# A change to a kernel

A Trainium2 kernel in raw Bass. Each change is traced through the code before it is run; then its result is given, and at the end why.

## The inputs

From the reference program:

~~~python
D_MODEL = 2048
BATCH = 1
SEQ = 128
DEPTH = 1
DEC_BATCH = 1
DEC_SEQ = 512
PAST_LEN = 128
GRID_W = 64
DN_HEADS = 8
DN_DK = 128
DN_DV = 128
DN_CONV = 5
ML_HEADS = 4
ML_DK = 128
ML_DV = 256
CHUNK = 64
N_EXPERTS = 16
EC_CAPACITY = 2
D_EXPERT = 1024
N_MOD = 6
EPS = 1e-6
DN_QK = DN_HEADS * DN_DK
DN_V = DN_HEADS * DN_DV
ML_QK = ML_HEADS * ML_DK
ML_V = ML_HEADS * ML_DV
DN_CONV_CH = 2 * DN_QK + DN_V
IN_SIZES = (DN_QK, DN_QK, DN_V, DN_V, 2 * DN_HEADS, 2 * DN_HEADS,
            ML_QK, ML_QK, ML_V, ML_V, 2 * ML_HEADS, 2 * ML_HEADS,
            D_MODEL, D_MODEL)
D_IN = sum(IN_SIZES)
kernel_name = 'hybrid_deltanet_mlstm_ec_diffusion_step'
_drawn_inputs = setup_inputs
def setup_inputs(seed: int = 0) -> dict:
    key = jax.random.key(seed)
    ks = iter(jax.random.split(key, 40))
    f32 = jnp.float32
    D = D_MODEL
    def nrm(shape, scale):
        return jax.random.normal(next(ks), shape, f32) * scale
    def gain(shape):
        return 1.0 + nrm(shape, 0.02)
    dt = jnp.exp(jax.random.uniform(next(ks), (DEPTH, 2, DN_HEADS), f32, -6.9, -2.3))
    a_init = jax.random.uniform(next(ks), (DEPTH, 2, DN_HEADS), f32, 1.0, 16.0)
    f_bias = jax.random.uniform(next(ks), (DEPTH, 2, ML_HEADS), f32, 3.0, 6.0)
    return {
        'x_prompt': nrm((BATCH, SEQ, D), 1.0),
        'x_sample': nrm((DEC_BATCH, DEC_SEQ, D), 1.0),
        'state_dn': nrm((DEC_BATCH, DEPTH, 2, DN_HEADS, DN_DK, DN_DV), 0.1),
        'state_ml_c': nrm((DEC_BATCH, DEPTH, 2, ML_HEADS, ML_DK, ML_DV), 0.1),
        'state_ml_n': nrm((DEC_BATCH, DEPTH, 2, ML_HEADS, ML_DK), 0.1),
        'state_ml_m': nrm((DEC_BATCH, DEPTH, 2, ML_HEADS), 0.5),
        'c': nrm((DEC_BATCH, D), 1.0),
        'c_ctx': nrm((D,), 1.0),
        'w_mod': nrm((DEPTH, D, N_MOD * D), 0.5 * D ** -0.5),
        'b_mod': nrm((DEPTH, N_MOD * D), 0.02),
        'pre1_gain': gain((DEPTH, D)),
        'w_in': nrm((DEPTH, D, D_IN), D ** -0.5),
        'b_in': nrm((DEPTH, D_IN), 0.02),
        'dn_conv_w': nrm((DEPTH, DN_CONV, DN_CONV_CH), DN_CONV ** -0.5),
        'dn_a_log': jnp.log(a_init),
        'dn_dt_bias': dt + jnp.log(-jnp.expm1(-dt)),
        'dn_onorm': gain((DEPTH, DN_DV)),
        'ml_i_bias': nrm((DEPTH, 2, ML_HEADS), 0.1),
        'ml_f_bias': f_bias,
        'ml_onorm': gain((DEPTH, ML_HEADS, ML_DV)),
        'w_up_a': nrm((DEPTH, DN_V, D), DN_V ** -0.5),
        'w_up_b': nrm((DEPTH, ML_V, D), ML_V ** -0.5),
        'w_out': nrm((DEPTH, D, D), D ** -0.5),
        'post1_gain': gain((DEPTH, D)),
        'pre2_gain': gain((DEPTH, D)),
        'w_router': nrm((DEPTH, D, N_EXPERTS), D ** -0.5),
        'w_gate': nrm((DEPTH, N_EXPERTS, D, D_EXPERT), D ** -0.5),
        'w_up': nrm((DEPTH, N_EXPERTS, D, D_EXPERT), D ** -0.5),
        'w_down': nrm((DEPTH, N_EXPERTS, D_EXPERT, D), D_EXPERT ** -0.5),
        'post2_gain': gain((DEPTH, D)),
    }
def setup_inputs(seed=0):
    import zlib
    import numpy as np
    out = dict(_drawn_inputs(seed))
    spreads = {}
    factors = {'state_ml_c': 2.963,
     'state_ml_n': 4.22,
     'state_ml_m': 2.889,
     'ml_onorm': 4.866,
     'post1_gain': 3.479,
     'post2_gain': 8.0}
    for name, (base, spread) in spreads.items():
        noise = np.random.default_rng([zlib.crc32(name.encode()), seed]).standard_normal(out[name].shape)
        drawn = base * np.exp(spread * noise) if base else spread * noise
        out[name] = jnp.asarray(drawn.astype(out[name].dtype))
    for name, factor in factors.items():
        out[name] = (out[name] * factor).astype(out[name].dtype)
    return out
~~~

## The kernel

This version passes the check below. Parts that the changes do not touch are left out, as marked.

~~~python
from contextlib import ExitStack
import numpy as np
import concourse.bass as bass
from concourse import mybir
ALU = mybir.AluOpType
ACT = mybir.ActivationFunctionType
F32 = mybir.dt.float32
F32R = mybir.dt.float32r
BF16 = mybir.dt.bfloat16
U32 = mybir.dt.uint32
AX = mybir.AxisListType
P = 128
# ... lines 13 to 17 left out
GRID_W = 64
# ... lines 19 to 55 left out
class Bank:
    def __init__(self, tensor, filled, emptied, names):
        self.t, self.filled, self.emptied = tensor, filled, emptied
        self.before = {name: n for n, name in enumerate(names)}
    def wait_free(self, eng, step, fill):
        wait(eng, self.emptied, self.before[step, fill])
    def wait_filled(self, eng, step, fill):
        wait(eng, self.filled, self.before[step, fill] + 1)
    def wait_emptied(self, eng, step, fill):
        wait(eng, self.emptied, self.before[step, fill] + 1)
# ... lines 66 to 69 left out
        self.sem = sem
# ... lines 71 to 79 left out
def h4(ap):
    return ap.rearrange("p (h n) -> p h n", h=4)
# ... lines 82 to 85 left out
def rows_of_columns(pe, k, bank, columns4, d):
    for h in range(4):
        pe.matmul(bank[:, h * P:(h + 1) * P], columns4[:, h:h + 1].to_broadcast([P, P]), k.ident, start=(h == 0),
                  stop=False, is_transpose=True, skip_group_check=True)
    return pe.matmul(h4(bank[:]), k.ident_bf[:], all_heads(k.neg_bf[:, d, :]), start=False, stop=True,
# ... lines 91 to 95 left out
MOD_GROUPS = 6
# ... lines 97 to 127 left out
def phase_front(nc, k):
# ... lines 129 to 132 left out
    with ExitStack() as mem:
# ... lines 134 to 179 left out
        CUT = CHUNKS[0][1] - NP_TOK
# ... lines 181 to 203 left out
        bank = [[k.bank[2 * b], k.bank[2 * b + 1]] for b in range(2)]
# ... lines 205 to 218 left out
        with nc.Block() as block:
# ... lines 220 to 265 left out
            def _(pool):
# ... lines 267 to 272 left out
                for n in range(N_TILES - 2):
# ... lines 274 to 276 left out
                    elif n < T_MLQ:
                        pool.wait_ge(s["silu"], n + 2)
                    elif n < PAIR_TILE:
                        pool.wait_ge(s["evac"], n + 4)
                    elif n % 2 == 0:
# ... lines 282 to 293 left out
            def _(pe):
# ... lines 295 to 311 left out
                def turn_mod(g):
# ... lines 313 to 315 left out
                    for u in range(4):
                        mm = pe.transpose(mod_turn(g)[:, u * P:(u + 1) * P], rows[:, u * P:(u + 1) * P], k.ident)
                    mm.then_inc(s["mod_turned"], 1)
                def turn_x(kk):
                    if kk >= 2:
                        pe.wait_ge(s["h_affine"], kk - 1)
                    for t in range(TT):
                        out = x_prompt[kk % 2][:, 0:P] if t == 0 else x_sample[kk % 2][:, (t - 1) * P:t * P]
                        mm = pe.transpose(out, x_tok[:, t, kk * P:(kk + 1) * P], k.ident)
# ... lines 325 to 393 left out
                for o in range(QK_TILES + 1, N_CLASSIC):
# ... lines 395 to 397 left out
                    if o == T_MLQ + 1:
                        pe.wait_ge(s["gates_read"], 1)
                        pe.wait_ge(s["mod_stored"], 2)
                        for t in range(TT):
                            mm = pe.transpose(k.bank[6][:, t * 48:(t + 1) * 48], gm[:, t * P:(t + 1) * P],
                                              k.ident[0:48, 0:48])
                        mm.then_inc(s["gates_turned"], 1)
                for p in range(N_PAIRS):
# ... lines 406 to 427 left out
                    if p == VECTOR_PAIR + 1:
                        pe.wait_ge(s["vec_ready"], 1)
                        pe.transpose(k.bank[4][:, 0:P], k.vec[:].rearrange("p v c k -> p (v c k)"), k.ident
# ... lines 431 to 444 left out
            def _(act):
# ... lines 446 to 460 left out
                def copy_mod(g):
                    act.wait_ge(s["mod_used"], KT * (g + 1))
                    wait(act, s["mod_turned"], g)
                    for j in range(4):
                        cp = act.activation(rows[32 * j:32 * j + 2, :], mod_sum(g)[32 * j:32 * j + 2, :], ACT.Copy)
# ... lines 466 to 475 left out
                def high(o):
                    place = FRONT_PLACE["win", o]
                    wait_landed(act, place)
                    act.activation(w_hi[1 - o % 2][:].rearrange("p k n -> p (k n)"), ring[place % FRONT_SLOTS][:],
                                   ACT.Copy).then_inc(s["win_high"], 1)
# ... lines 481 to 526 left out
                def to_columns(out, banks, b, r0=0, r1=P):
                    out = out[r0:r1, NP_TOK:T].rearrange("p (c r) -> p r c", r=ROWS)
                    cut = CUT // GRID_W
                    for dst, src in ((out[:, 0:cut, :], banks[0][r0:r1, P:P + CUT]),
                                     (out[:, cut:ROWS, :], banks[1][r0:r1, 0:NS_TOK - CUT])):
# ... lines 532 to 543 left out
                def s_high(i, out, src):
                    act.wait_ge(s["s_sum"], i + 1)
                    act.activation(out, src, ACT.Copy).then_inc(s["s_high"], 1)
                def part_high(p, j):
# ... lines 548 to 554 left out
                    act.activation(part_hi[m % HI_SLOTS][:], part(p, j)[:], ACT.Copy).then_inc(s["part_high"], 1)
# ... lines 556 to 571 left out
                for p in range(N_PAIRS):
# ... lines 573 to 575 left out
                    act.activation(u2[:], bank_a[:, 0:HALF_T], ACT.Copy)
# ... lines 577 to 599 left out
            def _(dve):
# ... lines 601 to 696 left out
                def t_sum(p, j):
# ... lines 698 to 702 left out
                    elif j == T3:
                        dve.wait_ge(s["b22_in"], 16 * (p + 1))
                        combine(out, part(p, B22)[:], b12[:], ALU.subtract).then_inc(s["t_sum"], 1)
                    elif j == T2:
# ... lines 707 to 750 left out
                for p in range(N_PAIRS):
                    na, nb = PAIR_TILE + 2 * p, PAIR_TILE + 2 * p + 1
                    turned = na < T_MLQ + PERM_TILES
                    cut = CUT // GRID_W
# ... lines 755 to 767 left out
                    c21, c22 = ((columns_of(ob[b][:], cut, ROWS) if turned else ob[b][:, HALF_T:T]) for b in range(2))
# ... lines 769 to 793 left out
                    if turned:
                        dve.tensor_tensor(ob[0][:, 0:P], ob[0][:, 0:P], bank_a[:, 0:P], ALU.add)
                        c11 = columns_of(ob[0][:], 0, cut)
# ... lines 797 to 810 left out
                    if turned:
                        add_out(ob[1][:, 0:P], bank_d[:, 0:P], bias(nb), u2[:, 0:P])
                        made = add_out(columns_of(ob[1][:], 0, cut), grid(bank_d[:, P:HALF_T]), bias(nb),
# ... lines 814 to 824 left out
A_FILLS = [["kT", "G", "KK", *first] + [f"{x}{s}" for s in LEVELS[1:]] + ["XTend", "KS", "P", "O"]
           for x, first in (("Y", ["XY1"]), ("XT", []))]
FIRST_STEP, LAST_STEP = 0, TT - 1
FRESH = ("kT", "vT", "KK", "QK")
KEEP_V1, KEEP_KK1, KEEP_QK1, KEEP_V2, KEEP_QK2 = range(5)
def dn_left_out(q):
    return {FIRST_STEP: ("QS", "KS", *(FRESH if q % 2 else ())), 3: FRESH, LAST_STEP: (*FRESH, "S")}
B_FILLS = [["vT", "QK"] + [f"XY{s}" for s in LEVELS[1:]] + ["QS", "S"], ["vT", "QK", "QS", "S"]]
EARLY_HEADS = (3, 4)
def a_names(q):
    names = in_steps(A_FILLS[q % 2], dn_left_out(q))
    for step in EARLY_HEADS:
# ... lines 837 to 839 left out
def columns(ap, s, other, heads=P):
    if s == P // 2:
        return bass.AP(ap.tensor, ap.offset + (s if other else 0), [list(ap.ap[0]), [heads, 4], [1, s]])
    pair = [s, 2] if other else [3 * s, 2]
    return bass.AP(ap.tensor, ap.offset + (s if other else 0),
                   [list(ap.ap[0]), [heads, 4], [4 * s, P // (4 * s)], pair, [1, s]])
def phase_deltanet(nc, k):
    with ExitStack() as mem:
# ... lines 848 to 850 left out
            return [sb(f"{name}{q}", [P, 4, P]) for q in range(4)]
        staged = [sb(f"dn_staged{d}", [P, 24, P]) for d in range(2)]
        ktok, vtok, DT, sc = (quads(n) for n in ("ktok", "vtok", "decayT", "scoresT"))
        XT, KK, vn, vs = (quads(n) for n in ("XT", "keys_keys", "vnew", "vweighted"))
        NT = [sb(f"LT{p}", [P, 2, 4, P]) for p in range(2)]
        E, O = ([[sb(f"X_{n}{p}_{b}", [P, 4, P]) for b in range(2)] for p in range(2)] for n in ("even", "odd"))
        Y = [sb(f"Y{p}", [P, 4, P]) for p in range(2)]
        strip = [[sb(f"LT_level{s}_{p}", [P, 4, P]) for s in LEVELS] for p in range(2)]
        S = [[sb(f"S{'ps'[x]}{q}", [P, 4, P]) for q in range(4)] for x in range(2)]
        A = [Bank(k.bank[q], k.sem(f"dnA_filled{q}"), k.sem(f"dnA_emptied{q}"), a_names(q)) for q in range(4)]
        B = [Bank(k.bank[4 + q], k.sem(f"dnB_filled{q}"), k.sem(f"dnB_emptied{q}"), in_steps(B_FILLS[q % 2], dn_left_out(q))) for q in range(4)]
        landed = [k.sem(f"dn_landed{d}") for d in range(2)]
        v_landed = [k.sem(f"dn_v_landed{d}") for d in range(2)]
        used = [k.sem(f"dn_stage_used{d}") for d in range(2)]
        zeroed, state_in, prompt_done, state_out = (k.sem(n) for n in ("dn_zeroed", "dn_state_in", "dn_prompt_done",
                                                                       "dn_state_out"))
        QUADS = [(q, q % 2, 4 * (q // 2)) for q in range(4)]
        x24, e24, l24, gg = (mem.enter_context(nc.sbuf_tensor(n, [P, TT, 24], F32)) for n in (
            "gate_x", "gate_e", "gate_l", "gate_gg"))
# ... lines 870 to 875 stand in the diff
        spilled, v_back, kk_back, qk_back = (k.sem("dn_" + n) for n in ("spilled", "v_back", "kk_back", "qk_back"))
        SPILLED = {1: 16 * 12, 2: 16 * 20}
        def keys_of(step, q):
            return (q - q % 2, q, q, q ^ 1, q)[step]
        def tile_at(step, d):
            return step if d == 0 or step == 0 else TT - step
        def values_of(step, q):
            return q - q % 2 if step == FIRST_STEP else q
        def cut(eng, p, n):
            s = LEVELS[n]
            both = NT[p][:]
            lower_upper = bass.AP(both.tensor, both.offset, [list(both.ap[0]), [P, 4], [2 * s, P // (2 * s)],
                                                             [4 * P + s, 2], [1, s]])
            cells = dict(b=P // (2 * s), two=2)
            mask = k.level(n).rearrange("p (b two s) -> p b two s", **cells).unsqueeze(1)
            return eng.tensor_tensor(strip[p][n][:].rearrange("p h (b two s) -> p h b two s", **cells), lower_upper,
                                     mask.to_broadcast([P, 4, P // (2 * s), 2, s]), ALU.mult)
        def steps(eng, body):
            for step in range(TT):
                body(step, (step, (TT - step) % TT), min(step, 1))
        with nc.Block() as block:
            @block.sync
            def _(sp):
# ... lines 899 to 928 left out
                for q in range(4):
                    A[q].wait_emptied(sp, 1, "KK")
                    keep(KEEP_KK1, q, KK)
# ... lines 932 to 946 left out
                for q in range(4):
                    A[q].wait_filled(sp, 2, "O")
                    bring(KEEP_QK2, q, vn, qk_back)
                for p in range(2):
                    sp.wait_ge(LT_made[p], 4)
                for q in range(4):
                    bring(KEEP_KK1, q, KK, kk_back)
# ... lines 954 to 956 left out
                    bring(KEEP_V1, q, vtok, v_back)
                for q in range(4):
                    A[q].wait_filled(sp, 3, "O")
                    bring(KEEP_QK1, q, vn, qk_back)
                sp.wait_ge(k.rows_out, 16)
                sp.wait_ge(k.last_stored, 32)
                sp.wait_ge(prompt_done, 4)
                for q, d, h0 in QUADS:
                    sp.dma_start(k.o_sdn[d, h0:h0 + 4].rearrange("h p n -> p h n"), S[0][q][:]
                                 ).then_inc(state_out, 16)
                sp.wait_ge(state_out, 64)
            @block.gpsimd
            def _(pool):
                pool.memset(k.o_dn[:], 0.0)
                for q in range(4):
                    pool.memset(S[0][q][:], 0.0)
                pool.drain().then_inc(zeroed, 1)
                def strips_of(step, tiles, _):
# ... lines 975 to 981 stand in the diff
            def _(pe):
                def fill(bank, step, name, args, width=P):
                    bank.wait_free(pe, step, name)
                    for h in range(4):
                        terms = args(h)
                        for n, (lhs, rhs) in enumerate(terms):
                            mm = pe.matmul(bank.t[:, h * width:(h + 1) * width], lhs, rhs, start=(n == 0),
                                           stop=(n == len(terms) - 1))
                    mm.then_inc(bank.filled, 1)
                def turn(bank, step, name, src):
                    bank.wait_free(pe, step, name)
                    for h in range(4):
                        mm = pe.transpose(bank.t[:, h * P:(h + 1) * P], src(h), k.ident)
                    mm.then_inc(bank.filled, 1)
                def wait_rows(step, d, arrived):
                    pe.wait_ge(arrived[0 if step == FIRST_STEP else d], 16 if step == FIRST_STEP else 16 * (step + 1 - d))
                def queries_state(step, q, d, h0, x):
                    fill(B[q], step, "QS", lambda h: [(staged[d][:, h0 + h, :], S[x][q][:, h, :])])
# ... lines 1000 to 1004 left out
                def body(step, tiles, x):
                    read = (staged[0], staged[0]) if step == FIRST_STEP else staged
# ... lines 1007 to 1012 left out
                        turn(B[q], step, "vT", lambda h: read[d][:, 16 + h0 + h, :])
                    if step == FIRST_STEP:
                        pe.wait_ge(bf, 3)
                    if step not in EARLY_HEADS:
                        decay_rows(step)
                    for q, d, h0 in fresh:
                        fill(A[q], step, "KK", lambda h: [(kh(h), kh(h))])
                    for q, d, h0 in fresh:
                        fill(B[q], step, "QK", lambda h: [(kh(h), read[d][:, h0 + h, :])])
                    for p in range(2):
                        pe.wait_ge(first_strip[p], step + 1)
                        turn(A[2 * p], step, "XY1", lambda h: strip[p][0][:, h, :])
                    if not fresh:
                        for q, d, h0 in QUADS[1::2]:
                            wait_rows(step, d, landed)
                            queries_state(step, q, d, h0, x)
                    for n, s in enumerate(LEVELS[1:], 1):
                        c = (n + 1) % 2
                        for p in range(2):
# ... lines 1032 to 1037 stand in the diff
                            turn(A[2 * p + 1], step, f"XT{s}", lambda h: O[p][c][:, h, :])
                        for p in range(2):
                            A[2 * p].wait_emptied(pe, step, f"Y{s}")
                            A[2 * p + 1].wait_emptied(pe, step, f"XT{s}")
                            fill(B[2 * p], step, f"XY{s}", lambda h: [(XT[2 * p][:, h, :], Y[p][:, h, :])])
                    for q, d, h0 in QUADS:
                        p = q // 2
                        pe.wait_ge(even_ready[p], step * 7 + 7) if d == 0 else B[2 * p].wait_emptied(pe, step, "XY64")
                        pe.wait_ge(carried[p], step * 6 + 6)
                        turn(A[q], step, "XTend", lambda h: (E, O)[d][p][0][:, h, :])
                    if step + 1 in EARLY_HEADS:
                        decay_rows(step + 1)
                    pe.wait_ge(zeroed, 1) if x == 0 else pe.wait_ge(state_in, 64)
                    if step > FIRST_STEP:
                        for q, d, h0 in QUADS:
                            if fresh or d == 0:
                                queries_state(step, q, d, h0, x)
                            fill(A[q], step, "KS", lambda h: [(staged[d][:, 8 + h0 + h, :], S[x][q][:, h, :])])
                    for q, d, h0 in QUADS:
                        if step > FIRST_STEP:
# ... lines 1058 to 1064 left out
                    for q, d, h0 in QUADS:
                        fill(A[q], step, "O", lambda h: [(sc[q][:, h, :], vn[q][:, h, :])])
                        if step < LAST_STEP:
                            keys = ktok[keys_of(step, q)]
                            fill(B[q], step, "S", lambda h: [(keys[:, h, :], vs[q][:, h, :])])
# ... lines 1070 to 1076 left out
            def _(act):
# ... lines 1078 to 1085 left out
                act.activation(k.eG[:], k.G[:], ACT.Exp)
                act.activation(k.wS[:], k.wS[:], ACT.Exp)
                act.activation(k.eT[:], k.g_tot[:], ACT.Exp)
                act.drain().then_inc(ba, 1)
                def decays(step):
                    for q, d, h0 in QUADS:
                        A[q].wait_filled(act, step, "G")
                        for h in range(4):
                            c = d * 8 + h0 + h
                            ex = act.activation(DT[q][:, h, :], A[q].t[:, h * P:(h + 1) * P], ACT.Exp,
                                                bias=col(k.nG[:], tile_at(step, d), c, c + 1))
                        ex.then_inc(A[q].emptied, 1)
                def body(step, tiles, x):
                    fresh = {0: QUADS[0::2], 1: QUADS, 2: QUADS}.get(step, ())
                    for q, d, h0 in fresh:
                        A[q].wait_filled(act, step, "kT")
                        act.activation(ktok[q][:], h4(A[q].t[:]), ACT.Copy).then_inc(A[q].emptied, 1)
                        B[q].wait_filled(act, step, "vT")
                        act.activation(vtok[q][:], h4(B[q].t[:]), ACT.Copy).then_inc(B[q].emptied, 1)
                    if step not in EARLY_HEADS:
# ... lines 1106 to 1112 stand in the diff
                    for n, s in enumerate(LEVELS[1:], 1):
                        for p in range(2):
                            A[2 * p].wait_filled(act, step, f"Y{s}")
                            act.activation(Y[p][:], h4(A[2 * p].t[:]), ACT.Copy).then_inc(A[2 * p].emptied, 1)
                            A[2 * p + 1].wait_filled(act, step, f"XT{s}")
                            act.activation(XT[2 * p][:], h4(A[2 * p + 1].t[:]), ACT.Copy
                                           ).then_inc(A[2 * p + 1].emptied, 1)
                            b = n % 2
                            act.activation(columns(E[p][b][:], s, True), columns(O[p][1 - b][:], s, True), ACT.Copy)
                            act.activation(columns(O[p][b][:], s, False), columns(O[p][1 - b][:], s, False), ACT.Copy
                                           ).then_inc(carried[p], 1)
                    for q, d, h0 in QUADS:
                        A[q].wait_filled(act, step, "XTend")
                        act.activation(XT[q][:], h4(A[q].t[:]), ACT.Copy).then_inc(A[q].emptied, 1)
                    if step + 1 in EARLY_HEADS:
                        decays(step + 1)
                    if step in SPILLED:
                        act.wait_ge(spilled, SPILLED[step])
                    for q, d, h0 in QUADS:
                        A[q].wait_filled(act, step, "P")
                        for h in range(4):
                            c = d * 8 + h0 + h
                            ex = act.activation(vn[q][:, h, :], A[q].t[:, h * P:(h + 1) * P], ACT.Copy,
                                                scale=col(k.beta[:], tiles[d], c, c + 1))
                            if step < LAST_STEP:
# ... lines 1138 to 1143 stand in the diff
                dve.tensor_tensor(x24[:, :, 0:16], k.gates[:, :, 16:32], all_heads(k.rowp[:, R_DT:R_DT + 16], TT),
                                  ALU.add)
                dve.scalar_tensor_tensor(out=x24[:, :, 16:24], in0=k.gates[:, :, 40:48], scalar=-1.0,
                                         in1=all_heads(k.rowp[:, R_FB:R_FB + 8], TT), op0=ALU.mult, op1=ALU.subtract)
                dve.drain()
                dve.scalar_tensor_tensor(out=e24[:], in0=x24[:], scalar=-1.0, in1=x24[:], op0=ALU.mult, op1=ALU.min
                                         ).then_inc(bf, 1)
                dve.tensor_copy(k.ident_bf[:], k.ident)
                for d in range(2):
                    dve.tensor_copy(k.neg_bf[:, d, :], k.neg[d])
                dve.tensor_tensor(k.ci[:], k.gates[:, :, 32:40], all_heads(k.rowp[:, R_IB:R_IB + 8], TT), ALU.add)
                dve.wait_ge(ba, 1)
                dve.scalar_tensor_tensor(out=gg[:], in0=x24[:], scalar=0.0, in1=l24[:], op0=ALU.max, op1=ALU.add)
                dve.drain()
                dve.scalar_tensor_tensor(out=gg[:, :, 0:16], in0=gg[:, :, 0:16], scalar=-1.0,
                                         in1=all_heads(al[:], TT), op0=ALU.mult, op1=ALU.mult)
                dve.tensor_scalar(gg[:, :, 16:24], gg[:, :, 16:24], -1.0, None, ALU.mult)
                dve.drain().then_inc(bf, 1)
                dve.wait_ge(bp, 1)
# ... lines 1163 to 1166 left out
                dve.tensor_copy(k.g_tot[:], cum[2][:, :, 0:16])
                dve.tensor_copy(k.b_tot[:], cum[2][:, :, 16:24])
                dve.drain()
                dve.tensor_scalar(k.nG[:], k.G[:], -1.0, None, ALU.mult)
                dve.tensor_tensor(k.wS[:], k.g_tot[:], k.G[:], ALU.subtract)
                dve.tensor_tensor(k.ci[:], k.ci[:], k.b_ml[:], ALU.subtract)
                dve.drain().then_inc(bf, 1)
                dve.wait_ge(ba, 2)
                dve.tensor_scalar(k.neg_eG[:], k.eG[:], -1.0, None, ALU.mult)
                dve.tensor_tensor(k.bw[:], k.beta[:], k.wS[:], ALU.mult)
                dve.drain()
                dve.wait_ge(zeroed, 1)
                def carry(p, n):
                    s, b = LEVELS[n], n % 2
                    old, heads = (k.ident, 0) if n == 0 else (O[p][1 - b][:], P)
                    dve.tensor_copy(columns(E[p][b][:], s, True), columns(old, s, True, heads))
                    dve.tensor_copy(columns(O[p][b][:], s, False), columns(old, s, False, heads))
                def triangles(step, p):
                    for q, d, h0 in QUADS[2 * p:2 * p + 2]:
# ... lines 1186 to 1195 stand in the diff
                        for h in range(4):
                            c = d * 8 + h0 + h
                            op = dve.scalar_tensor_tensor(
                                out=NT[p][:, 1 - d, h, :], in0=keys[:, h, :],
                                scalar=col(k.beta[:], tile_at(step, d), c, c + 1), in1=DT[q][:, h, :],
                                op0=ALU.mult, op1=ALU.mult)
# ... lines 1202 to 1208 stand in the diff
                    bank.wait_filled(dve, step, f"XY{s}")
                    old, heads = (k.ident, 0) if n == 0 else (E[p][1 - b][:], P)
                    product = bank.t[:]
                    if n > 0:
                        dve.wait_ge(carried[p], step * 6 + n)
                    dve.tensor_tensor(columns(E[p][b][:], s, False), columns(old, s, False, heads),
                                      columns(product, s, False), ALU.subtract).then_inc(even_ready[p], 1)
                    dve.tensor_tensor(columns(O[p][b][:], s, True), columns(old, s, True, heads),
                                      columns(product, s, True), ALU.subtract).then_inc(bank.emptied, 1)
                def body(step, tiles, x):
# ... lines 1219 to 1236 stand in the diff
                                op = dve.tensor_tensor(sc[q][:], h4(B[q - d].t[:]), DT[q][:], ALU.mult)
                                if d == 1:
                                    op.then_inc(B[q - 1].emptied, 1)
                        if step > FIRST_STEP and n == 2:
                            for q, d, h0 in QUADS:
                                if step < 3:
                                    B[q].wait_emptied(dve, step, "QK")
                                else:
                                    dve.wait_ge(qk_back, 64 * (step - 2))
                                dve.tensor_tensor(sc[q][:], vn[q][:], DT[q][:], ALU.mult)
                    if step > FIRST_STEP:
                        for q, d, h0 in QUADS:
                            B[q].wait_filled(dve, step, "QS")
                            for h in range(4):
                                c = d * 8 + h0 + h
                                o = col(k.o_dn[:], tiles[d], (h0 + h) * P, (h0 + h + 1) * P)
                                op = dve.scalar_tensor_tensor(out=o, in0=B[q].t[:, h * P:(h + 1) * P],
                                                              scalar=col(k.eG[:], tiles[d], c, c + 1), in1=o,
                                                              op0=ALU.mult, op1=ALU.add)
                            op.then_inc(B[q].emptied, 1)
                            A[q].wait_filled(dve, step, "KS")
                            if step < 3:
                                dve.wait_ge(spilled, SPILLED[step])
                            else:
                                dve.wait_ge(v_back, 64 * (step - 2))
                            for h in range(4):
                                c = d * 8 + h0 + h
                                op = dve.scalar_tensor_tensor(out=vtok[q][:, h, :], in0=A[q].t[:, h * P:(h + 1) * P],
                                                              scalar=col(k.neg_eG[:], tiles[d], c, c + 1),
                                                              in1=vtok[q][:, h, :], op0=ALU.mult, op1=ALU.add)
                            op.then_inc(A[q].emptied, 1)
                    dve.drain()
# ... lines 1269 to 1274 stand in the diff
                            dve.drain()
                        o = col(k.o_dn[:], tiles[d], h0 * P, (h0 + 4) * P)
                        dve.tensor_tensor(o, o, A[q].t[:], ALU.add).then_inc(A[q].emptied, 1)
                        if step < LAST_STEP:
                            B[q].wait_filled(dve, step, "S")
                            for h in range(4):
                                c = d * 8 + h0 + h
                                op = dve.scalar_tensor_tensor(out=S[x][q][:, h, :], in0=S[x][q][:, h, :],
                                                              scalar=col(k.eT[:], tiles[d], c, c + 1),
                                                              in1=B[q].t[:, h * P:(h + 1) * P], op0=ALU.mult,
                                                              op1=ALU.add)
                            op.then_inc(B[q].emptied, 1)
                    dve.drain()
                    if x == 0:
                        dve.sem_inc(prompt_done, 4)
                steps(dve, body)
M_FILLS = {"A": ["kT", "QK", "NP1", "NP3"], "B": ["v01", "NQ0", "NQ2", "S0", "S2"],
           "C": ["v23", "NQ1", "NQ3", "S1", "S3"], "D": ["Cbc", "Mbc", "NP0", "NP2"]}
ML_LEFT_OUT = {FIRST_STEP: [f"NQ{h}" for h in range(4)], LAST_STEP: ["kT"] + [f"S{h}" for h in range(4)]}
def phase_mlstm(nc, k):
    DA = DV_ML + 1
    with ExitStack() as mem:
# ... lines 1297 to 1304 left out
        S = [dirs(f"C{'ps'[x]}", [P, 4, DA]) for x in range(2)]
# ... lines 1306 to 1309 left out
        bank = [{f: Bank(k.bank[4 * d + n], k.sem(f"ml{f}_filled{d}"), k.sem(f"ml{f}_emptied{d}"), in_steps(M_FILLS[f], ML_LEFT_OUT))
                 for n, f in enumerate("ABCD")} for d in range(2)]
# ... lines 1312 to 1327 left out
        with nc.Block() as block:
# ... lines 1329 to 1366 left out
            def _(pe):
                def body(step, tiles, x, buf, loads):
                    staged = staged2[buf] if step > FIRST_STEP else (k.ml_first, k.ml_first)
# ... lines 1370 to 1385 left out
                    for d in range(2):
                        b = bank[d]
                        if step == FIRST_STEP:
# ... lines 1389 to 1391 left out
                        if step < LAST_STEP:
                            b["A"].wait_free(pe, step, "kT")
                            for h in range(4):
                                mm = pe.transpose(b["A"].t[:, h * P:(h + 1) * P], staged[d][:, 4 + h, :], k.ident)
                            mm.then_inc(b["A"].filled, 1)
                        for n, f in enumerate("BC"):
                            b[f].wait_free(pe, step, ("v01", "v23")[n])
                            for j in range(4):
                                mm = pe.transpose(b[f].t[:, j * P:(j + 1) * P], staged[d][:, 8 + 4 * n + j, :], k.ident)
# ... lines 1401 to 1411 left out
                    if step > FIRST_STEP:
# ... lines 1413 to 1422 left out
                    for h in range(4):
                        for d in range(2):
                            within(d, h)
                            if h < 2 and step > FIRST_STEP:
# ... lines 1427 to 1437 left out
            def _(act):
                def output(step, d, h):
# ... lines 1440 to 1442 left out
                    op = act.activation(o, nu[step % 2][d][:, h, 0:DV_ML], ACT.Copy,
# ... lines 1444 to 1446 left out
                def body(step, tiles, x, buf, loads):
                    for d in range(2):
                        b = bank[d]
                        if step < LAST_STEP:
                            b["A"].wait_filled(act, step, "kT")
                            wait(act, s[d]["kw"], step)
                            act.activation(ktok[d][:], h4(b["A"].t[:]), ACT.Copy).then_inc(b["A"].emptied, 1)
                        for n, f in enumerate("BC"):
                            b[f].wait_filled(act, step, ("v01", "v23")[n])
                            act.activation(vtok[d][:, 2 * n:2 * n + 2, 0:DV_ML],
                                           b[f].t[:].rearrange("p (h n) -> p h n", h=2), ACT.Copy
                                           ).then_inc(b[f].emptied, 1)
                    for d in range(2):
                        b = bank[d]
                        b["D"].wait_filled(act, step, "Mbc")
                        act.activation(nMl[d][:].unsqueeze(2), h4(b["D"].t[:])[:, :, END[d]:END[d] + 1], ACT.Copy)
# ... lines 1463 to 1465 left out
                        act.drain().then_inc(b["D"].emptied, 1)
                    for d in range(2):
                        act.wait_ge(s[d]["enm"], step + 1)
                        if step > FIRST_STEP:
# ... lines 1470 to 1472 left out
                    for h in range(4):
                        for d in range(2):
                            if step > FIRST_STEP:
                                fq = "BC"[h % 2]
                                bank[d][fq].wait_filled(act, step, f"NQ{h}")
                                act.activation(nu[step % 2][d][:, h, :], bank[d][fq].t[:, 0:DA], ACT.Copy,
                                               scale=inter[d][:, h:h + 1]).then_inc(bank[d][fq].emptied, 1)
# ... lines 1480 to 1493 left out
            def _(dve):
# ... lines 1495 to 1523 left out
                def body(step, tiles, x):
                    for d in range(2):
                        b = bank[d]
                        b["D"].wait_filled(dve, step, "Cbc")
                        dve.tensor_reduce(mx[d][:], h4(b["D"].t[:]), AX.X, ALU.max).then_inc(b["D"].emptied, 1)
# ... lines 1529 to 1539 left out
                    for d in range(2):
# ... lines 1541 to 1543 left out
                        dve.scalar_tensor_tensor(out=PT[d][:], in0=h4(b["A"].t[:]), scalar=K_SCALE, in1=ET[d][:],
                                                 op0=ALU.mult, op1=ALU.mult).then_inc(b["A"].emptied, 1)
# ... lines 1546 to 1550 left out
                    for h in range(4):
                        for d in range(2):
# ... lines 1553 to 1555 left out
                            if step == FIRST_STEP:
                                dve.tensor_copy(this[:, h, :], b[fp].t[:, 0:DA]).then_inc(b[fp].emptied, 1)
                            else:
                                b[fq].wait_emptied(dve, step, f"NQ{h}")
                                dve.tensor_tensor(this[:, h, :], this[:, h, :], b[fp].t[:, 0:DA], ALU.add
                                                  ).then_inc(b[fp].emptied, 1)
# ... lines 1562 to 1572 left out
                    for h in range(4 if step < LAST_STEP else 0):
                        for d in range(2):
                            f = bank[d]["BC"[h % 2]]
                            f.wait_filled(dve, step, f"S{h}")
                            dve.scalar_tensor_tensor(out=S[x][d][:, h, :], in0=S[x][d][:, h, :],
                                                     scalar=carry[d][:, h:h + 1], in1=f.t[:, 0:DA],
                                                     op0=ALU.mult, op1=ALU.add).then_inc(f.emptied, 1)
# ... lines 1580 to 1591 left out
def phase_branch_outputs(nc, k):
    with ExitStack() as mem:
# ... lines 1594 to 1605 left out
        with nc.Block() as block:
# ... lines 1607 to 1619 left out
            def _(act):
# ... lines 1621 to 1626 left out
                for n in range(2):
                    act.wait_ge(k.merge_landed[n], 16)
                    act.activation(k.merge_hi[n][:], k.merge_ring[:, n], ACT.Copy).then_inc(first_high, 1)
                act.wait_ge(ml_rs_made, 1)
                for t in range(TT):
                    for h in range(H_ML):
                        v = k.o_ml[:, t, h * DV_ML:(h + 1) * DV_ML]
                        op = act.activation(v, v, ACT.Copy, scale=ml_rs[:, t, h:h + 1])
                    op.then_inc(ml_scaled, 1)
            @block.vector
            def _(dve):
# ... lines 1638 to 1640 left out
                def gate(b, t):
                    y, g = ((k.yaT, k.z_gate), (k.ybT, k.mo_gate))[b]
                    for half in range(2):
                        dve.wait_ge(turned, 2 * TT * b + 2 * t + half + 1)
                        src, cs = h4(bank(b, t, half)[:]), slice(4 * half, 4 * half + 4)
# ... lines 1646 to 1669 left out
            def _(pe):
                for b, (o, scaled) in enumerate(((k.o_dn, dn_scaled), (k.o_ml, ml_scaled))):
                    for t in range(TT):
                        pe.wait_ge(scaled, t + 1)
                        for half in range(2):
# ... lines 1675 to 1677 left out
                            for j in range(4):
                                c = 4 * half + j
                                mm = pe.transpose(bank(b, t, half)[:, j * P:(j + 1) * P], o[:, t, c * P:(c + 1) * P],
                                                  k.ident)
# ... lines 1682 to 1689 left out
def phase_merge(nc, k):
    def overlay(stack, specs):
        return [stack.enter_context(nc.sbuf_tensor(n, shape, dt)) for n, shape, dt in specs]
    with ExitStack() as mem:
# ... lines 1694 to 1744 left out
        with nc.Block() as block:
# ... lines 1746 to 1789 left out
            def _(pe):
# ... lines 1791 to 1830 left out
                def turn_h(t):
                    for b in range(4):
# ... lines 1833 to 1835 left out
                        for j in range(4):
                            kk = 4 * b + j
                            mm = pe.transpose(k.bank[4 + b][:, j * P:(j + 1) * P], y2[:, t, kk * P:(kk + 1) * P], k.ident)
# ... lines 1839 to 1847 left out
                def turn_logits(group):
                    pe.wait_ge(s["logits_copied"], group + 1)
                    for t in GROUPS[group]:
                        mm = pe.transpose(back_bank(group)[:, t * N_EXP:(t + 1) * N_EXP], logT[:, t * P:(t + 1) * P],
                                          k.ident[0:N_EXP, 0:N_EXP])
                    mm.then_inc(s["logits_back"], 1)
                def turn_affinities(group):
                    pe.wait_ge(s["aff"], group + 1)
                    for t in GROUPS[group]:
                        out = k.bank[2][0:N_EXP, 0:P] if t == 0 else k.bank[3][0:N_EXP, (t - 1) * P:t * P]
                        mm = pe.transpose(out, aff[:, t, :], k.ident)
# ... lines 1859 to 1880 left out
                pe.transpose(k.bank[0][0:CAP, 0:N_EXP], val[:], k.ident[0:N_EXP, 0:N_EXP])
                pe.transpose(k.bank[0][0:CAP, N_EXP:2 * N_EXP], indf[:], k.ident[0:N_EXP, 0:N_EXP]
                             ).then_inc(s["choice_turned"], 1)
            @block.scalar
            def _(act):
                def high(n):
# ... lines 1887 to 1889 left out
                    act.activation(w_hi[n % 2][:], slot(n), ACT.Copy).then_inc(s["w_high"], 1)
                def split(kk, part):
                    lo, hi = PARTS[part]
                    return act.activation(y_hi[part][:, kk, :], y[:, kk, lo:hi], ACT.Copy)
                def evict(c, t):
# ... lines 1895 to 1903 left out
                    act.activation(y2[:, t, 512 * c:512 * (c + 1)], fill_bank(f)[:], ACT.Copy)
# ... lines 1905 to 1915 left out
                def copy_turned(t):
                    for b in range(4):
# ... lines 1918 to 1920 left out
                        act.activation(hT[t % 2][:, 4 * b:4 * b + 4, :], h4(k.bank[4 + b][:]), ACT.Copy
                                       ).then_inc(s["copied"], 1)
                def copy_logits(group):
                    a, b = GROUPS[group][0], GROUPS[group][-1] + 1
                    act.wait_ge(s["logits"], b)
                    act.activation(logT[:, a * P:b * P], k.bank[group][0:N_EXP, 0:(b - a) * P], ACT.Copy
                                   ).then_inc(s["logits_copied"], 1)
                def high_expert(n):
                    act.wait_ge(k.expert_landed[n], 16)
                    act.activation(first_hi[n][:], h4(k.expert_ring[:, n]), ACT.Copy).then_inc(k.we_high, 1)
# ... lines 1931 to 2142 left out
def phase_experts(nc, k):
# ... lines 2144 to 2147 left out
    with ExitStack() as mem:
# ... lines 2149 to 2180 left out
        with nc.Block() as block:
# ... lines 2182 to 2219 left out
            def _(pe):
                def turn_x(i, b, r):
# ... lines 2222 to 2226 left out
                    for j in range(4):
                        kk = 4 * r + j
                        mm = pe.transpose(x_bank(0 if first else 1, r)[:, j * P:j * P + CAP], xe[b % 2][:, kk * P:(kk + 1) * P],
                                          k.ident[0:CAP, 0:CAP])
                    mm.then_inc(s["xe_turned"], 1)
                def turn_hidden(i, b, c):
                    pe.wait_ge(s["hidden"], i * 4 + (2 * b + c + 3))
                    pe.wait_ge(s["h_lowed"], i * 4 + (2 * b + c + 1))
                    for f in range(4):
                        mm = pe.transpose(h_bank[:, f * P:f * P + CAP], hr[:, f * P:(f + 1) * P],
                                          k.ident[0:CAP, 0:CAP])
# ... lines 2238 to 2287 left out
            def _(act):
                def high(n):
# ... lines 2290 to 2292 left out
                    act.activation(w_hi[n % NSPLIT][:], w[:, n % NSLOT].rearrange("p (k n) -> p k n", n=HALF), ACT.Copy
                                   ).then_inc(s["we_high"], 1)
                def x_high(e, r):
                    act.wait_ge(s["xe_turned"], 4 * e + r + 1)
                    act.activation(x_hi[:, 4 * r:4 * r + 4, :], h4(x_bank(e, r)[:])[:, :, 0:CAP], ACT.Copy
# ... lines 2298 to 2302 left out
                def hidden_high(e, c):
                    act.wait_ge(s["h_turned"], 2 * e + c + 2)
                    act.activation(h_hi[:, 4 * c:4 * c + 4, :], h4(h_bank[:])[:, :, 0:CAP], ACT.Copy
                                   ).then_inc(s["h_high"], 1)
                def gated(e, c):
# ... lines 2308 to 2310 left out
                    act.activation(ye[e % 2][:, c * 512:(c + 1) * 512], down_bank[c][0:CAP, :], ACT.Copy,
# ... lines 2312 to 2341 left out
            def _(dve):
# ... lines 2343 to 2350 left out
                def x_low(e, r):
                    dve.wait_ge(s["x_high"], 4 * e + r + 1)
                    dve.tensor_tensor(x_lo[:, 4 * r:4 * r + 4, :], h4(x_bank(e, r)[:])[:, :, 0:CAP],
# ... lines 2354 to 2359 left out
                def hidden_low(e, c):
                    dve.wait_ge(s["h_high"], 2 * e + c + 1)
                    dve.tensor_tensor(h_lo[:, 4 * c:4 * c + 4, :], h4(h_bank[:])[:, :, 0:CAP],
# ... lines 2363 to 2402 left out
def build(nc, ins, outs):
    with ExitStack() as ctx:
# ... lines 2405 to 2417 left out
        k.bank = [ctx.enter_context(nc.psum_tensor(f"bank{b}", [P, 512], F32)) for b in range(8)]
# ... lines 2419 to 2426 left out
        k.ident = k.const[:, C_ID:C_ID + P]
# ... lines 2428 to 2433 left out
        with ExitStack() as front:
            k.gates = sb(front, "gates", [P, TT, 48])
            with ExitStack() as split:
                _, k.h_lo_sum = (split.enter_context(nc.sbuf_tensor(n, [P, 2, KT, T // 2], F32, side="right"))
# ... lines 2438 to 2489 left out
def mod_tiles(w):
    halves = w.reshape(KT, P, MOD_GROUPS, 2, 1024)[:, :, 0:2].transpose(3, 0, 1, 2, 4)
    whole = w.reshape(KT, P, MOD_GROUPS, D)[:, :, 2:].transpose(2, 0, 1, 3)
    return np.concatenate([halves.reshape(-1, P, D), whole.reshape(-1, P, D)])
# ... lines 2494 to 2548 left out
~~~

## The check

Each version is built for the chip and then run in the instruction-level simulator with its race detector on. The run must end, and the outputs must be finite and agree with the reference within bounds. A version can fail by a data race, a semaphore race, a deadlock, NaN or inf, wrong values, a read of memory that it has not written, or a refusal by the build. The simulator fills memory that was never written with NaN and refuses most reads of bytes that still belong to an earlier tile.

## Change 1, to the kernel above

~~~diff
--- before.py
+++ after.py
@@ -870,6 +870,7 @@
         al = sb("gate_al", [P, 16])
         bf, ba, bp = (k.sem(n) for n in ("gates_by_vector", "gates_by_scalar", "gates_by_tensor"))
         gate_bank = k.bank[7]
+        base_ready = [k.sem(f"dn_base_ready{p}") for p in range(2)]
         first_strip, strips, even_ready, carried, LT_made = (
             [k.sem(f"dn_{n}{p}") for p in range(2)] for n in ("first_strip", "strips", "even_ready", "carried",
                                                               "LT_made"))
@@ -975,7 +976,7 @@
                     for n in range(1, len(LEVELS)):
                         for p in range(2):
                             if n == 1:
-                                pool.wait_ge(LT_made[p], step + 1)
+                                pool.wait_ge(first_strip[p], step + 1)
                             cut(pool, p, n).then_inc(strips[p], 1)
                 steps(pool, strips_of)
             @block.tensor
@@ -1032,6 +1033,8 @@
                             pe.wait_ge(even_ready[p], step * 7 + n)
                             if n > 1:
                                 pe.wait_ge(carried[p], step * 6 + (n - 1))
+                            elif step in EARLY_HEADS:
+                                pe.wait_ge(base_ready[p], step - 2)
                             pe.wait_ge(strips[p], step * 6 + n)
                             fill(A[2 * p], step, f"Y{s}", lambda h: [(strip[p][n][:, h, :], E[p][c][:, h, :])])
                             (A if n == 1 else B)[2 * p].wait_emptied(pe, step, f"XY{s // 2}")
@@ -1106,7 +1109,10 @@
                         decays(step)
                     for q in range(4 if step in (1, 2) else 0):
                         A[q].wait_filled(act, step, "KK")
-                        act.activation(KK[q][:], h4(A[q].t[:]), ACT.Copy).then_inc(A[q].emptied, 1)
+                        act.activation(KK[q][:], h4(A[q].t[:]), ACT.Copy)
+                    for q in range(4 if step in (1, 2) else 0):
+                        act.wait_ge(LT_made[q // 2], step + 1)
+                        act.drain().then_inc(A[q].emptied, 1)
                     for q in range(4 if step in (1, 2) else 0):
                         B[q].wait_filled(act, step, "QK")
                         act.activation(vn[q][:], h4(B[q].t[:]), ACT.Copy).then_inc(B[q].emptied, 1)
@@ -1138,6 +1144,10 @@
                                 ex = act.activation(vs[q][:, h, :], A[q].t[:, h * P:(h + 1) * P], ACT.Copy,
                                                     scale=col(k.bw[:], tiles[d], c, c + 1))
                         ex.then_inc(A[q].emptied, 1)
+                    for p in range(2 if step + 1 in EARLY_HEADS else 0):
+                        act.activation(columns(E[p][0][:], 1, True), columns(k.ident, 1, True, 0), ACT.Copy)
+                        act.activation(columns(O[p][0][:], 1, False), columns(k.ident, 1, False, 0), ACT.Copy
+                                       ).then_inc(base_ready[p], 1)
                 steps(act, body)
             @block.vector
             def _(dve):
@@ -1186,10 +1196,11 @@
                         if step == FIRST_STEP:
                             A[q - d].wait_filled(dve, step, "KK")
                             keys = h4(A[q - d].t[:])
+                        elif step < 3:
+                            A[q].wait_filled(dve, step, "KK")
+                            keys = h4(A[q].t[:])
                         else:
-                            if step < 3:
-                                A[q].wait_emptied(dve, step, "KK")
-                            elif step == 4:
+                            if step == 4:
                                 dve.wait_ge(kk_back, 64)
                             keys = KK[keys_of(step, q)][:]
                         A[q].wait_emptied(dve, step, "G")
@@ -1202,7 +1213,6 @@
                     if step == FIRST_STEP:
                         op.then_inc(A[2 * p].emptied, 1)
                     dve.drain().then_inc(LT_made[p], 1)
-                    cut(dve, p, 0).then_inc(first_strip[p], 1)
                 def halves(step, n, p):
                     s, b = LEVELS[n], n % 2
                     bank = (A if n == 0 else B)[2 * p]
@@ -1219,18 +1229,16 @@
                     if x == 1:
                         dve.wait_ge(state_in, 64)
                     for q, d, h0 in QUADS:
-                        if d == 0:
+                        if d == 0 and step not in EARLY_HEADS:
                             A[q].wait_filled(dve, step, "G")
                             carry(q // 2, 0)
                     for p in range(2):
                         if step not in EARLY_HEADS:
                             triangles(step, p)
-                        if step == FIRST_STEP:
-                            halves(step, 0, p)
+                            cut(dve, p, 0).then_inc(first_strip[p], 1)
                     for n in range(len(LEVELS)):
                         for p in range(2):
-                            if step > FIRST_STEP or n > 0:
-                                halves(step, n, p)
+                            halves(step, n, p)
                         if step == FIRST_STEP and n == 0:
                             for q, d, h0 in QUADS:
                                 B[q - d].wait_filled(dve, step, "QK")
@@ -1269,6 +1277,8 @@
                     if step + 1 in EARLY_HEADS:
                         for p in range(2):
                             triangles(step + 1, p)
+                        for p in range(2):
+                            cut(dve, p, 0).then_inc(first_strip[p], 1)
                     for q, d, h0 in QUADS:
                         A[q].wait_filled(dve, step, "O")
                         if x == 0 and d == 1:
~~~

### Trace

1. The diff, hunk by hunk.
- Setup: two new semaphores, `base_ready[0..1]`.
- Pool `strips_of`: the n == 1 wait moves from `LT_made[p]` to `first_strip[p]`.
- PE level loop: at n == 1 in steps 3 and 4, a new wait `base_ready[p] >= step - 2`.
- ACT, steps 1 and 2: the copy of bank A[q] "KK" into `KK[q]` loses its increment. A second loop waits `LT_made[q // 2] >= step + 1`, then drains and increments `A[q].emptied`.
- ACT, end of steps 2 and 3: writes base columns of `E[p][0]` and `O[p][0]` from `k.ident`, then increments `base_ready[p]`.
- DVE `triangles`: in steps 1 and 2, `keys` becomes `h4(A[q].t[:])` (PSUM) behind `wait_filled`, replacing `KK` in SBUF behind `wait_emptied`.
- DVE `cut(dve, p, 0)` leaves `triangles`. It now follows each call in the body, or follows both early calls.
- DVE `carry` is skipped in steps 3 and 4, and step 0 runs `halves` in the general loop.

2. Counts of `first_strip` and `LT_made`. Step 0 gives 1 per p, step 1 gives 2, step 2 gives 3. The early calls at the end of step 2 give 4, and those at the end of step 3 give 5. PE waits `first_strip[p], step + 1` and Pool now waits the same value. The cut follows `dve.drain().then_inc(LT_made[p], 1)` on DVE, so reaching `first_strip` implies that NT is complete. Pool therefore still reads finished triangles. The sync queue's `LT_made[p], 4` keeps its meaning.

3. Can the new ACT wait close a cycle? Step 1: ACT runs `decays(1)`, copies KK from four banks, then waits `LT_made[0] >= 2`. DVE's `triangles(1, 0)` needs A[0] and A[1] "KK" filled and "G" emptied. PE fills KK for q = 0..3 before it needs any KK emptied. G was emptied by ACT's earlier `decays`. DVE then cuts and runs `triangles(1, 1)`, which needs the same from banks 2 and 3, and only afterwards enters `halves`. So both LT_made values reach 2 without ACT passing its wait. PE may stop at `turn(A[0], "XY1")`, which needs KK emptied, but nothing in DVE's triangles depends on that turn. Step 2 repeats this with value 3. There is no cycle.

4. Step 0 order: `triangles(0,0)`, cut, `triangles(0,1)`, cut, then `halves(0,0,0)`. Bank A[0] KK is released by `op.then_inc(A[2 * p].emptied, 1)` inside `triangles`, so XY1 can be turned. Delaying the first `halves` removes no needed release.

5. Base columns: who writes, who reads? At s = 1 the "other" columns are 1 and 2 of every four, and the remaining ones are 0 and 3. ACT writes E columns 1,2 and O columns 0,3; DVE's `halves` at n = 0 writes E columns 0,3 and O columns 1,2. The writes are disjoint. The first reader is PE at n = 1 with c = 0. Step 3 waits for `base_ready` 1 and step 4 for 2; ACT gives one per p at the end of step 2 and one at the end of step 3. PE's `XT2` turn of O follows that wait on the same queue. DVE's n = 1 read of E comes behind `carried[p] >= step * 6 + 1`, which ACT posts after the base writes. ACT's own n = 1 copies wait for PE fills that follow `base_ready`. These reads are ordered.

6. Does the early base write overtake step 2's readers of `E[p][0]` and `O[p][0]`? The last are the XTend transposes, and ACT has passed `A[q].wait_filled(act, step, "XTend")` for all four q before its P copies. PE had itself waited for `even_ready`, `carried` and XY64 emptied as it needed. The old contents are dead by then.

7. Operands: the ACT base copy uses the same `columns` helper that ACT already takes for levels 2 and up, with `k.ident` broadcast over heads by step 0 as DVE did. The new triangle has one PSUM tensor, `in0`, and `DT[q]` in SBUF, within the one-PSUM-input limit for VectorE. `KK` in SBUF is still written; `triangles(3)` reads `KK[q ^ 1]` after ACT's drains and DVE's later waits on `carried`, so the removed `wait_emptied` is covered there. The sync store of KK at step 1 waits on the drained increment.

8. Now bank A[q] itself during steps 1 and 2. Before, DVE did `A[q].wait_emptied(dve, step, "KK")` and read SBUF, so only ACT read the bank. After, ACT does `A[q].wait_filled(act, step, "KK")` followed by `act.activation(KK[q][:], h4(A[q].t[:]), ACT.Copy)`, and DVE does `A[q].wait_filled(dve, step, "KK")` followed by four `scalar_tensor_tensor` operations with `in0=keys[:, h, :]` from that bank. Question: does another wait separate them?

9. Candidates. DVE's `A[q].wait_emptied(dve, step, "G")` is posted by `decays`, before ACT's KK copy, so it does not show that copy finished. ACT's wait on `LT_made` stands after all four copies, so it orders DVE's reads before the release, not against the copies. `carry` waits only for G filled. None orders the pair.

10. Timing, step 1, q = 0: both engines wait for the same increment of `dnA_filled0`. ACT's copy covers 512 columns; the Trainium skill's PSUM bank is 2 KiB, so each tile is a whole bank over 128 partitions. DVE reads head 0 of bank 0 while ACT streams it. The same can occur for q = 1..3, and again in step 2.

11. Are two reads harmless? They change no bytes and the values would be right in an ideal memory. The Trainium skill's PSUM page says otherwise: any two engines on one bank and quadrant at once collide, ScalarE read with VectorE read included, with an error and wrong data for the readers. A semaphore must separate them by bank. None does here. What remains uncertain is whether the race detector also counts read against read.

12. Weighing. Counts, liveness and the base columns hold. The one fault is the pair of unordered reads of bank A[q] by ACT and DVE in steps 1 and 2, both released by one increment and overlapping on practically any schedule. It is first met in step 1 on bank 0. The forecast is a data race, as a PSUM bank conflict. The residual chance of passing is that two reads are not counted as a conflict.

Verdict before the run: it fails with a data race (chance of passing: 27 in 100).

### Result

The version failed with a data race.

~~~text
PsumBankConflict: PSUM bank conflict (core 0): DVE READ(bank0) and the earlier Activation READ(bank0) both use PSUM bank 0, partitions 0-31, and nothing orders them: the earlier instruction is Activation instruction #699 and engine DVE is only synchronized with Activation instructions through #686.
Prior Instruction I-14439 : ACT Activation wait:S[dnA_filled0]>=16 out=[dt.float32@keys_keys0_set:[[512, 128], [1, 512]]] in=[dt.float32@bank0_set:[[512, 128], [1, 512]], 0, 1, 0] func=ActivationFunctionType.Copy 
Current Instruction I-15191 : DVE TensorScalarPtr wait:S[dnA_emptied0]>=15 out=[dt.float32@LT0_set+512:[[1024, 128], [1, 128]]] in=[dt.float32@bank0_set:[[512, 128], [1, 128]], dt.float32@beta_set+16:[[80, 128], [1, 1]], dt.float32@decayT0_set:[[512, 128], [1, 128]]] op0=AluOpType.mult reverse0=False op1=AluOpType.mult reverse1=False apply_transpose=False is_tensor_scalar_addr=False is_scalar_tensor_tensor=True is_tensor_tensor_scan=False negate_second_output=False 
~~~

## Trying a fix

Steps 8 to 10 found this fault. Prior #699 is ACT's step 1 copy into `KK[0]`, behind `dnA_filled0>=16`; current I-15191 is DVE's product, whose `dnA_emptied0>=15` shows only "G" released, so DVE knows ACT only through #686. Moving ACT's copies behind `LT_made` orders both steps' reads.

~~~diff
--- before.py
+++ after.py
@@ -1110,8 +1110,6 @@
                     for q in range(4 if step in (1, 2) else 0):
                         A[q].wait_filled(act, step, "KK")
-                        act.activation(KK[q][:], h4(A[q].t[:]), ACT.Copy)
-                    for q in range(4 if step in (1, 2) else 0):
                         act.wait_ge(LT_made[q // 2], step + 1)
-                        act.drain().then_inc(A[q].emptied, 1)
+                        act.activation(KK[q][:], h4(A[q].t[:]), ACT.Copy).then_inc(A[q].emptied, 1)
                     for q in range(4 if step in (1, 2) else 0):
                         B[q].wait_filled(act, step, "QK")
~~~

`LT_made[p]` is posted by a DVE drain after both quads' products, so each ACT read follows DVE's, and the copy's own increment still releases the bank once. DVE needs only "G" released and "KK" filled, both available while ACT waits, so no cycle closes. `triangles(3)` still follows the copies through `carried`. The main risk is a second fault, hidden so far, in the moved strips or base columns; their counts recount cleanly. Chance of passing: 86 in 100.

The patched version passed the check.

The run confirms that `LT_made` ahead of the copy orders both reads, and it shows no second fault; the patched version was not run on a chip. The patch cures the fault. It gives up the overlap of ACT's "KK" copies with DVE's triangles of the same pair, and keeps the change's PSUM operand, moved cuts and base columns.

## Why change 1 failed

The deciding rule is in the message and in the Trainium skill's PSUM page: two engines on one bank and quadrant need an order, reads included. Before the change, `A[q].wait_emptied(dve, step, "KK")` and the SBUF `KK` operand kept DVE off the bank. On a chip an error and wrong data are to be expected where the reads overlap; this kernel was not run on a chip.

The trace in hindsight. Step 9 decided it, by showing that G's release and the late `LT_made` wait do not order the two reads.

One claim has no support in the code. Step 10 states that DVE reads head 0 "while ACT streams it", and step 12 says "overlapping on practically any schedule". ACT issues its copies only after `decays(1)` over four banks, while DVE may start on bank 0 once its own G is emptied and KK filled. By the printed waits DVE can finish reading that bank before ACT starts, and ACT can finish before DVE starts. The message calls ACT's read the earlier one; it shows missing order, not overlap.

The result settles step 11's doubt: the detector does count read against read. The counts of step 2, the base columns of step 5 and the liveness of step 3 hold when recounted, and the patched version, which keeps those parts of the change, passed.

To carry over. When an operand moves from an SBUF copy to the PSUM bank being copied, check that a semaphore orders the new reader against the copying engine's read. The same holds for any accesses of two engines to one bank and quadrant, reads or writes, whichever columns they touch. A wait placed after the copy protects only the bank's release.
